# A change to a kernel

A Trainium2 kernel in Tile for eight cores. Each change is traced through the code before it is run; then its result is given, and at the end why.

## The inputs

From the reference program:

~~~python
D_MODEL = 1024
BATCH = 1
SEQ = 1024
DEPTH = 1
CTX_LEN = 256
GRID_W = 64
N_MOD = 9
EPS = 1e-6
D_FF = 2816
ATTN_HEADS = 8
ATTN_KV_HEADS = 2
HEAD_DIM = 64
ROPE_AXIS_DIM = HEAD_DIM // 2
ROPE_THETA = 10000.0
BLOCK_Q = 128
GLA_HEADS = 4
GLA_DK = 64
GLA_DV = 128
GLA_RANK = 16
GLA_GATE_NORM = 16.0
GLA_CHUNK = 64
ATTN_Q_W = ATTN_HEADS * HEAD_DIM
ATTN_KV_W = ATTN_KV_HEADS * HEAD_DIM
GLA_K_W = GLA_HEADS * GLA_DK
GLA_V_W = GLA_HEADS * GLA_DV
N_BRANCH = 2
IN_SIZES = (ATTN_Q_W, ATTN_KV_W, ATTN_KV_W, GLA_K_W, GLA_K_W, GLA_V_W, GLA_V_W, 2 * GLA_RANK, N_BRANCH * D_MODEL)
IN_SPLITS = tuple(int(v) for v in np.cumsum(IN_SIZES)[:-1])
IN_WIDTH = int(sum(IN_SIZES))
kernel_name = "hybrid_gqa_gla_macaron_dit_layer"
_drawn_inputs = setup_float32
def setup_float32(seed: int = 0) -> dict:
    key = jax.random.key(0)
    ks = jax.random.split(key, 19)
    def nrm(k, shape, scale):
        return jax.random.normal(k, shape, jnp.float32) * scale
    D = D_MODEL
    return {
        "x": nrm(ks[0], (BATCH, SEQ, D), 1.0),
        "c": nrm(ks[1], (BATCH, D), 1.0),
        "ctx": nrm(ks[2], (BATCH, CTX_LEN, D), 1.0),
        "c_ctx": nrm(ks[3], (D,), 1.0),
        "w_mod": nrm(ks[4], (DEPTH, D, N_MOD * D), 0.5 * D ** -0.5),
        "b_mod": nrm(ks[5], (DEPTH, N_MOD * D), 0.02),
        "g_norm": 1.0 + nrm(ks[6], (DEPTH, 3, D), 0.02),
        "w_ffn_up": nrm(ks[7], (DEPTH, 2, D, 2 * D_FF), D ** -0.5),
        "w_ffn_down": nrm(ks[8], (DEPTH, 2, D_FF, D), D_FF ** -0.5),
        "w_in": nrm(ks[9], (DEPTH, D, IN_WIDTH), D ** -0.5),
        "g_q": 1.0 + nrm(ks[10], (DEPTH, HEAD_DIM), 0.02),
        "g_k": 1.0 + nrm(ks[11], (DEPTH, HEAD_DIM), 0.02),
        "w_decay": nrm(ks[12], (DEPTH, 2, GLA_RANK, GLA_K_W), GLA_RANK ** -0.5),
        "b_decay": nrm(ks[13], (DEPTH, 2, GLA_K_W), 0.1),
        "g_gla": 1.0 + nrm(ks[14], (DEPTH, GLA_DV), 0.02),
        "w_branch": nrm(ks[15], (DEPTH, N_BRANCH, ATTN_Q_W, D), ATTN_Q_W ** -0.5),
        "b_gate": nrm(ks[16], (DEPTH, N_BRANCH * D), 0.1),
        "w_out": nrm(ks[17], (DEPTH, D, D), D ** -0.5),
        "g_final": 1.0 + nrm(ks[18], (D,), 0.02),
    }
def setup_float32(seed=0):
    import zlib
    import numpy as np
    out = dict(_drawn_inputs(seed))
    spreads = {}
    factors = {'ctx': 5.422,
     'c_ctx': 4.585,
     'b_mod': 3.422,
     'g_norm': 8.0,
     'g_q': 8.0,
     'g_k': 8.0,
     'w_decay': 2.808,
     'b_decay': 8.0,
     'g_gla': 8.0,
     'b_gate': 8.0,
     'g_final': 2.904}
    for name, (base, spread) in spreads.items():
        noise = np.random.default_rng([zlib.crc32(name.encode()), seed]).standard_normal(out[name].shape)
        drawn = base * np.exp(spread * noise) if base else spread * noise
        out[name] = __import__('jax').numpy.asarray(drawn.astype(out[name].dtype))
    for name, factor in factors.items():
        out[name] = (out[name] * factor).astype(out[name].dtype)
    return out
def setup_inputs():
    return {k: jnp.asarray(v).astype(jnp.bfloat16) for k, v in setup_float32(0).items()}
~~~

## The kernel

This version passes the check below. Parts that the changes do not touch are left out, as marked.

~~~python
import contextlib
import itertools
import numpy as np
import ml_dtypes
import concourse.bass as bass
import concourse.tile as tile
from concourse import mybir
from concourse.replica_groups import get_cc_xor_peer_info
AF = mybir.ActivationFunctionType
OP = mybir.AluOpType
F32 = mybir.dt.float32
BF = mybir.dt.bfloat16
U8 = mybir.dt.uint8
AX = mybir.AxisListType
EPS = 1e-6
TOK = ("core_a", "core_b", "hbm")
G8 = [list(range(8))]
def input_shard_spec():
    return {
        "x": (None, ("core_a", "core_b"), None),
        "ctx": (None, ("core_a", "core_b"), None),
        "w_ffn_down": (None, None, "hbm", None),
    }
# ... lines 24 to 45 left out
        same = (i[:, None] // B) == (i[None, :] // B)
# ... lines 47 to 58 left out
def bc(ap, n, axis):
    a = ap.unsqueeze(axis)
    s = list(a.shape)
    s[axis] = n
    return a.to_broadcast(s)
def kernel(tc: tile.TileContext, ins: dict, outs: list) -> None:
    nc = tc.nc
    V, S, P, T = nc.vector, nc.scalar, nc.gpsimd, nc.tensor
# ... lines 67 to 70 left out
    SYNC = mybir.DependencyInfo(mybir.DependencyClass.Sync, mybir.DependencyReason.DATA)
    NOSYNC = mybir.DependencyInfo(mybir.DependencyClass.NoSync, mybir.DependencyReason.DATA)
    def order(first, then):
        tc.add_manual_dep(then.ins, first.ins.name, NOSYNC, reason="engine order")
    def table(name, after):
        t = S.preload_act_table_set(name)
        if after is not None:
            order(after, t)
        return t
    es = contextlib.ExitStack()
    with es:
        cp = es.enter_context(tc.tile_pool(name="const", bufs=1))
        ap0 = es.enter_context(tc.tile_pool(name="acts", bufs=1))
        wp = es.enter_context(tc.tile_pool(name="wts", bufs=8))
        phase = contextlib.ExitStack()
        es.enter_context(phase)
        def pools(tag):
            phase.close()
            return (phase.enter_context(tc.tile_pool(name="pa_" + tag, bufs=1, reuse_waits="tile")),
                    phase.enter_context(tc.tile_pool(name="wk_" + tag, bufs=2, reuse_waits="tile")))
        ap_, wk = pools("a")
        def mm(out, lhsT, rhs, start, stop, **kw):
            return T.matmul(out, lhsT, rhs, start=start, stop=stop, **kw)
        def mmk(out, lhsT, rhs, start, stop):
            return T.matmul(out, lhsT, rhs, start=start, stop=stop, skip_group_check=True)
        cpk = cp.tile([128, 3, 128], BF, name="cpk")
# ... lines 97 to 99 left out
        cr = cp.tile([42, 128], BF, name="cr")
# ... lines 101 to 104 left out
        wmA = ap_.tile([128, 8, 256], BF, name="wmA")
# ... lines 106 to 108 left out
        xs = ap_.tile([128, 2, 1024], BF, name="xs")
        cs = ap_.tile([64, 1024], BF, name="cs")
# ... lines 111 to 114 left out
        pr = cp.tile([33, 128], BF, name="pr")
        chain = []
        holds = []
        def wload(src, hold=None, eng=V):
            t = wp.tile([128, 4096], BF, tag="w")
            a, b = src.shape[1], src.shape[2]
            v = t[:, 0:a * b].rearrange("p (a b) -> p a b", a=a)
            if hold is not None:
                holds.append(eng.tensor_copy(t[0:1, 0:1], hold))
            dma = nc.sync.dma_start(out=v, in_=src)
            if len(chain) >= 2:
                tc.add_manual_dep(dma.ins, chain[-2].ins.name, SYNC, reason="at most two weight loads in flight")
            chain.append(dma)
            return v
        wup = [ins["w_ffn_up"][0, n].rearrange("(kt p) c -> p kt c", p=128) for n in range(2)]
        wdn = [ins["w_ffn_down"][0, n].rearrange("(ft p) d -> p ft d", p=128) for n in range(2)]
        UPS = [[(0, 2), (2, 3), (5, 3), (8, 3)], [(0, 4), (4, 4), (8, 3)]]
        DN = [(0, 4), (4, 4), (8, 3)]
        def upload(n, ci, hold=None, off=(0, 2816), eng=V):
            f0, nf = UPS[n][ci]
            return [wload(wup[n][:, :, bass.ds(half * 1408 + (o + f0 * 128), nf * 128)], hold, eng) for o in off]
        def pair_send(dst, src):
            with tc.collective(replica_groups=G8, alternate_barrier_sems=True, shared_outs=[dst], sems=1) as cc:
                (recv,) = cc.sems
                for arm in tc.SwitchCoreId([mybir.EngineType.Pool], n=128):
                    to = get_cc_xor_peer_info(arm.logical, 1)
                    cc.remote_dma(dst, src, remote_sem=recv, pid=to.peer_pid, routing_id=to.peer_routing_id,
                                  dma_engine_mask=to.peer_dma_mask)
                    cc.wait_inc(recv, bin(get_cc_xor_peer_info(arm.logical ^ 1, 1).peer_dma_mask).count("1"), acquire=[dst])
        ld1 = {0: []}
        for o in (0, 2816):
            t = wp.tile([128, 4096], BF, tag="w")
            ld1[0].append(t[:, 0:2048].rearrange("p (a b) -> p a b", a=8))
        def first(i, k0):
            return nc.sync.dma_start(out=ld1[0][i][:, k0:k0 + 4, :],
                                     in_=wup[0][:, k0:k0 + 4, bass.ds(half * 1408 + i * 2816, 256)])
        first(0, 0)
        onesb = cp.tile([128, 128], BF, name="onesb")
        V.memset(onesb[:], 1.0)
        onesD = cp.tile([128, 128], BF, name="onesD")
        V.memset(onesD[:], 1.0 / 1024)
        epsc = cp.tile([128, 1], F32, name="epsc")
        V.memset(epsc[:], EPS)
        identf = cp.tile([128, 128], F32, name="identf")
        V.tensor_copy(identf[:], identb)
        def rsq(out, x, scale, pre=None):
            a = S.activation(out, x, AF.Ln, scale=scale, bias=epsc[0:x.shape[0], 0:1])
            if pre is not None:
                order(pre, a)
            return S.activation(out, out, AF.Exp, scale=-0.5)
        prc = cp.tile([128, 57], F32, name="prc")
        modA = cp.tile([128, 2, 16], F32, name="modA")
        modB = cp.tile([128, 2, 56], F32, name="modB")
        bA = cp.tile([128, 2], F32, name="bA")
        sc = cp.tile([128, 2, 8], BF, name="sc")
        h0 = ap_.tile([128, 8, 160], BF, name="h0")
        def mcol(i, v):
            return modA[:, v, i * 8:(i + 1) * 8] if i < 2 else modB[:, v, (i - 2) * 8:(i - 1) * 8]
        def modpart(pp, w, nm, bias, out, tag):
            mp = pp.tile([128, nm, 2], F32, tag="st", bufs=2, name="mp" + tag)
# ... lines 175 to 177 left out
            mrow = ap_.tile([128, 2, nm], F32, name="mrow" + tag)
# ... lines 179 to 183 left out
            every = ap_.tile([128, 8, 2 * nm], F32, name="every" + tag)
# ... lines 185 to 188 left out
            def finish():
                V.tensor_copy(out[:].rearrange("p v (r m) -> p r v m", m=nm), every[:].rearrange("p r (v m) -> p r v m", v=2))
            return every, finish
        gs = cp.tile([128, 3, 2, 8], F32, name="gs")
        def mkgs(n):
            for v in range(2):
                V.scalar_tensor_tensor(gs[:, n, v, :], mcol(3 * n + 1, v), 1.0, prc[:, n * 8:(n + 1) * 8], OP.add, OP.mult)
        def modulate(wk, src, rs, n, Tk, out):
            for k in range(8):
                xh = wk.tile([128, Tk], F32, tag="xh", bufs=3)
                V.scalar_tensor_tensor(xh[:, 0:128], src[:, k, 0:128], gs[:, n, 0, k:k + 1], rs[:, 0:128], OP.mult, OP.mult)
                a = S.activation(out[:, k, 0:128], xh[:, 0:128], AF.Identity, bias=mcol(3 * n, 0)[:, k:k + 1])
                if Tk > 128:
                    V.scalar_tensor_tensor(xh[:, 128:Tk], src[:, k, 128:Tk], gs[:, n, 1, k:k + 1], rs[:, 128:Tk], OP.mult, OP.mult)
                    P.tensor_scalar(out[:, k, 128:Tk], xh[:, 128:Tk], mcol(3 * n, 1)[:, k:k + 1], None, OP.add)
            return a
        def glu(wk, pa, pb, act, f, sl):
            t = wk.tile([128, 320], F32, tag="sl", bufs=3, name="sl")
            w = t[:, 0:pa.shape[1]]
            a = S.activation(w, pa, AF.Silu)
            V.tensor_tensor(act[:, f, sl], w, pb, OP.mult)
            return a
        def fill(pp, n, tag, bufs):
            t = pp.tile([128, 512], F32, tag=tag, bufs=bufs, name="fill")
            for _ in range(n):
                mm(t[:], identb, wLw[:, 0:4, :].rearrange("p a b -> p (a b)"), True, True)
        def down(wk, pp, n, Tk, act, snd, rcv, part, own, fin, lag, consts=None, nb=5):
            wd = [wload(wdn[n][:, f0:f0 + nf, :], n3b[0:1, 0, 7, 0:1] if n and f0 == 0 else None) for f0, nf in DN]
            if consts is not None:
                consts()
            for d in range(8):
                pd = pp.tile([128, Tk], F32, tag="u", bufs=nb, name="pd")
                for f in range(11):
                    mm(pd[:], wd[f // 4][:, f % 4, d * 128:(d + 1) * 128], act[:, f, Tk:2 * Tk], f == 0, f == 10)
                part(d, pd[:], snd[:, d, :])
            pair_send(rcv[:], snd[:])
            with tc.manual_schedule(engines={mybir.EngineType.PE}):
                for d in range(8 + lag):
                    if d < 8:
                        acc = pp.tile([128, Tk], F32, tag="u", bufs=nb, name="acc")
                        for f in range(11):
                            mm(acc[:], wd[f // 4][:, f % 4, d * 128:(d + 1) * 128], act[:, f, 0:Tk], f == 0, f == 10)
                        own(d, acc[:])
                    if d >= lag:
                        fin(d - lag, rcv[:, d - lag, :])
        n1 = ap_.tile([128, 8, 320], BF, name="n1")
        act1 = ap_.tile([128, 11, 320], BF, name="act1")
        snd1 = ap_.tile([128, 8, 160], BF, name="snd1")
        rcv1 = ap_.tile([128, 8, 160], BF, name="rcv1")
        h1 = ap0.tile([128, 8, 160], F32, name="h1")
        n2 = ap0.tile([128, 8, 160], BF, name="n2")
        hg = cp.tile([128, 2, 8], F32, name="hg")
        with tc.psum_pool(name="ps1", bufs=1) as pp:
            with tc.manual_schedule(engines={mybir.EngineType.PE, mybir.EngineType.DVE, mybir.EngineType.Activation}):
                table("silu_and_others", None)
                ss = wk.tile([128, 3, 2], F32, tag="ss", bufs=1)
                V.memset(ss[:], 0.5)
                pt = pp.tile([128, 128], BF, tag="st", bufs=2, name="pt")
# ... lines 247 to 251 left out
                warm = pp.tile([128, 384], F32, tag="u", bufs=6, name="warm")
                def heat(n):
                    for _ in range(n):
                        mm(warm[:], identb, cpk[:].rearrange("p a b -> p (a b)"), True, True)
                heat(5)
                evA, finA = modpart(pp, lambda k, m: wmA[:, k, m * 128:(m + 1) * 128], 2, bA[:], modA, "A")
                for c in (1, 2, 3):
                    ld1[c] = upload(0, c, evA[0:1, 0, 0:1], eng=P)
                heat(1)
                xts = []
                for k in range(8):
                    if k % 3 == 0:
                        xts.append(pp.tile([128, 3, 320], BF, tag="u", bufs=6, name="xt"))
                for o in range(2):
                    for k in range(8):
                        T.transpose(xts[k // 3][:, k % 3, o * 128:o * 128 + 128], xs[:, o, k * 128:(k + 1) * 128], identb)
                for k in range(8):
                    T.transpose(xts[k // 3][:, k % 3, 256:320], cs[:, k * 128:(k + 1) * 128], identb[0:64, 0:64])
                heat(3)
                jk = wk.tile([128, 512], BF, tag="jk", bufs=2)
                jk2 = wk.tile([128, 512], BF, tag="jk", bufs=2)
                for j, s_ in enumerate((xs[:, 0, :], xs[:, 1, :], cs[:])):
                    n = s_.shape[0]
                    S.activation(jk[0:n], s_[:, 0:512], AF.Square, accum_out=ss[0:n, j, 0:1])
                    V.scalar_tensor_tensor(jk2[0:n], s_[:, 512:1024], 1.0, s_[:, 512:1024], OP.mult, OP.mult, accum_out=ss[0:n, j, 1:2])
# ... lines 277 to 279 left out
                n1p = ap_.tile([128, 8, 322], BF, name="n1p")
                rs1 = wk.tile([128, 3], F32, tag="rs1", bufs=1)
                def scaledtok(k):
                    xt = xts[k // 3][:, k % 3, :]
                    for v, sl in ((0, slice(0, 256)), (1, slice(256, 320))):
                        if k > 2:
                            V.tensor_scalar(n1p[:, k, sl], xt[:, sl], gs[:, 0, v, k:k + 1], None, OP.mult)
                        else:
                            S.activation(n1p[:, k, sl], xt[:, sl], AF.Copy, scale=gs[:, 0, v, k:k + 1])
# ... lines 289 to 295 left out
                ssh = wk.tile([128, 2, 3], BF, tag="ssh", bufs=1)
                ssf = wk.tile([128, 2, 3], F32, tag="ssf", bufs=1)
# ... lines 298 to 300 left out
                dg1 = wk.tile([128, 3, 2, 128], BF, tag="dg1", bufs=1)
# ... lines 302 to 304 left out
                for j in range(3):
                    nk = min(3, 8 - 3 * j)
                    S.copy(h0[:, 3 * j:3 * j + nk, 0:128], xts[j][:, 0:nk, 0:128])
                    V.tensor_copy(h0[:, 3 * j:3 * j + nk, 128:160], xts[j][:, 0:nk, 256:288])
                w = ld1[0]
                ps0 = [[pp.tile([128, 322], F32, tag="st" if fi * ab else "u", bufs=2 if fi * ab else 6, name="u")
                        for ab in range(2)] for fi in range(2)]
                rsp = pp.tile([128, 320], F32, tag="st", bufs=2, name="rsp")
                for k in (0, 3, 1, 2, 4, 5, 6, 7):
                    for fi in range(2):
                        for ab in range(2):
                            mm(ps0[fi][ab][:], w[ab][:, k, fi * 128:(fi + 1) * 128], n1p[:, k, :], k == 0, k == 7)
                    if k == 4:
                        for b in range(3):
                            n = 128 if b < 2 else 64
                            for i in range(2):
                                mm(rsp[:, b * 128:b * 128 + n], onesb[0:n, :], dg1[0:n, b, i, 0:n], i == 0, i == 1)
                rsb = wk.tile([128, 320], F32, tag="rsb", bufs=1)
                V.tensor_copy(rsb[:], rsp[:])
            def glu0(psa, psb, f):
                ws = wk.tile([128, 2, 2], F32, tag="ws", bufs=2)
                V.tensor_copy(ws[:, 0], psa[:, 320:322])
                V.tensor_copy(ws[:, 1], psb[:, 320:322])
                ta, tb = [wk.tile([128, 320], F32, tag="ta", bufs=4, name="ta") for _ in range(2)]
                V.tensor_tensor(ta[:], psa[:, 0:320], rsb[:], OP.mult)
                V.tensor_tensor(tb[:], psb[:, 0:320], rsb[:], OP.mult)
                av = act1[:, f, :].rearrange("p (o t) -> p o t", o=2)
                for v, (sl, dl) in enumerate(((slice(0, 256), slice(0, 128)), (slice(256, 320), slice(128, 160)))):
                    S.activation(ta[:, sl], ta[:, sl], AF.Silu, bias=ws[:, 0, v:v + 1])
                    a3, b3 = [t[:, sl].rearrange("p (o t) -> p o t", o=2) for t in (ta, tb)]
                    V.scalar_tensor_tensor(av[:, :, dl], b3, ws[:, 1, v:v + 1], a3, OP.add, OP.mult)
            for k in range(8):
                xt = xts[k // 3][:, k % 3, :]
                xh = wk.tile([128, 320], F32, tag="xh1", bufs=4, name="xh")
# ... lines 339 to 344 left out
            def const(arr, dt, name):
                h = nc.inline_tensor(arr, name=name)
                t = cp.tile(list(arr.shape), dt, name=name + "_sb")
                return t, h
# ... lines 349 to 351 left out
            ropet = cp.tile([128, 2, 128], F32, name="ropet")
            smh = nc.inline_tensor(smask, name="smask")
            smt = cp.tile([128, 4, 16], F32, name="smt")
            ggla = cp.tile([128, 128], BF, name="ggla")
            wdec = cp.tile([33, 2, 256], BF, name="wdec")
            order(last, P.memset(wdec[:], 0.0))
            rst = cp.tile([128, 4, 160], F32, name="rst")
# ... lines 359 to 361 left out
            rst2 = cp.tile([128, 4, 16], F32, name="rst2")
            order(last, P.memset(rst2[:], 1.0))
            P.memset(rst2[:, :, 0:1], 0.0)
            kva = ap0.tile([128, 8, 640], BF, name="kva")
            order(last, P.memset(kva[64:128, :, :], 1.0))
            qz = ap0.tile([128, 2, 2, 2, 128], BF, name="qz")
            order(last, P.memset(qz[:], 0.0))
            kc = ap0.tile([128, 2, 256], BF, name="kc")
            order(last, P.memset(kc[64:128, :, :], 1.0))
            vA = ap0.tile([128, 10, 2, 192], BF, name="vA")
            order(last, P.memset(vA[:], 1.0))
            wLw = cp.tile([128, 8, 128], BF, name="wLw")
            ident4 = cp.tile([128, 128, 4], BF, name="ident4")
            order(last, P.tensor_copy(ident4[:], bc(identb, 4, 2)))
            def late(out, in_, after=None):
                order(after or chain[-1], nc.sync.dma_start(out=out, in_=in_))
            def early_consts():
                late(out=pr[0:16, :], in_=ins["b_gate"][0, :].rearrange("(a b) -> a b", b=128))
                for i, g in enumerate(("g_q", "g_k")):
                    for j in range(2):
                        late(out=pr[16 + i:17 + i, j * 64:j * 64 + 64], in_=ins[g][0:1, :])
                late(out=pr[18:26, :], in_=ins["g_final"][:].rearrange("(a b) -> a b", b=128))
                late(out=pr[26:33, :], in_=ins["b_mod"][:, bass.ds(pid * 896 + 2048, 896)].rearrange("o (a b) -> (o a) b", b=128))
            def late_consts():
                late(out=mskt[:], in_=mskh[:])
                late(out=bdt[:], in_=bdh[:])
                late(out=ggla[:], in_=ins["g_gla"][0:1, :].to_broadcast([128, 128]))
                late(out=wdec[0:16, 0, :], in_=ins["w_decay"][0, 0])
                late(out=wdec[16:32, 1, :], in_=ins["w_decay"][0, 1])
                late(out=wdec[32:33, :, :], in_=ins["b_decay"][:, :, :])
                late(out=ropet[:].rearrange("p a b -> p (a b)"),
                                  in_=roph[bass.ds(pid, 1), :, :, :].rearrange("o p a b -> (o p) (a b)"))
                late(out=smt[:].rearrange("p a b -> p (a b)"),
                                  in_=smh[bass.ds(pid, 1), :, :].rearrange("o a b -> o (a b)").to_broadcast([128, 64]))
                late(out=wLw[:], in_=ins["w_in"][0].rearrange("(kt p) c -> p kt c", p=128)[:, :, 2304:2432])
            fin = []
            def between(ci):
                if ci == 0:
                    fin.append([wload(wmv[:, k0:k0 + 4, bass.ds(pid * 896 + 2048, 896)], act1[0:1, 0, 0:1]) for k0 in (0, 4)])
                    early_consts()
                if ci == 1:
                    pt2 = pp.tile([128, 128], BF, tag="st", bufs=2, name="pt2")
                    T.transpose(pt2[:, 0:33], pr[:, :], identb[0:33, 0:33])
                    V.tensor_copy(prc[:, 24:57], pt2[:, 0:33])
                if ci == 2:
                    fin.append(modpart(pp, lambda k, m: fin[0][k // 4][:, k % 4, m * 128:(m + 1) * 128], 7, prc[:, 50:57], modB, "B"))
            last = None
            for ci, (f0, nf) in enumerate(UPS[0]):
                w = ld1[ci] if ci in ld1 else upload(0, ci)
                if ci == 0:
                    for fi in range(2):
                        glu0(ps0[fi][0], ps0[fi][1], fi)
                else:
                    for fi in range(nf):
                        early = f0 + fi == 2
                        src = n1p if early else n1
                        ps = [pp.tile([128, src.shape[2]], F32, tag="u", bufs=6, name="u") for _ in range(2)]
                        for ab in range(2):
                            for k in range(8):
                                mm(ps[ab][:], w[ab][:, k, fi * 128:(fi + 1) * 128], src[:, k, :], k == 0, k == 7)
                        if early:
                            glu0(ps[0], ps[1], 2)
                            continue
                        last = glu(wk, ps[0][:], ps[1][:], act1, f0 + fi, slice(0, 320))
                between(ci)
            fin[1][1]()
            mkgs(1)
            mkgs(2)
            for v in range(2):
                V.tensor_scalar(hg[:, v, :], mcol(2, v), 0.5, None, OP.mult)
            pre = table("natural_log_exp_and_others", last)
        wi = ins["w_in"][0].rearrange("(kt p) c -> p kt c", p=128)
        hgs = ap_.tile([128, 8, 160], F32, name="hgs")
        n2p = ap_.tile([128, 8, 162], BF, name="n2p")
        V.tensor_copy(n2p[:, :, 160], mcol(3, 0))
        V.tensor_copy(n2p[:, :, 161], mcol(3, 1))
        h2 = ap0.tile([128, 8, 128], F32, name="h2")
        h2f = h2[:].rearrange("p a b -> p (a b)")
        kf = h2f[:, 0:160]
        vf = h2f[:, 160:480].rearrange("p (a b) -> p a b", a=2)
        gf = h2f[:, 480:960].rearrange("p (a b) -> p a b", a=3)
        wsh = cp.tile([128, 7, 2], F32, name="wsh")
        low = ap0.tile([33, 160], BF, name="low")
        V.memset(low[32:33, :], 1.0)
        with tc.psum_pool(name="ps1b", bufs=1) as pp:
            st2 = pp.tile([128, 160], F32, tag="st", bufs=1, name="st2")
            sq2 = []
            def scaled(d, out, in_, g):
                if d % 2:
                    S.activation(out, in_, AF.Copy, scale=g)
                else:
                    V.tensor_scalar(out, in_, g, None, OP.mult)
            def part1(d, a, out):
                scaled(d, out[:, 0:128], a[:, 0:128], hg[:, 0, d:d + 1])
                scaled(d, out[:, 128:160], a[:, 128:160], hg[:, 1, d:d + 1])
            def own1(d, a):
                V.scalar_tensor_tensor(h1[:, d, 0:128], a[:, 0:128], hg[:, 0, d:d + 1], h0[:, d, 0:128], OP.mult, OP.add)
                V.scalar_tensor_tensor(h1[:, d, 128:160], a[:, 128:160], hg[:, 1, d:d + 1], h0[:, d, 128:160], OP.mult, OP.add)
            def stat2(d):
                mm(st2[:], onesD[:], sq2[d][:], d == 0, d == 7)
            def fin1(d, r):
                V.tensor_tensor(h1[:, d, :], h1[:, d, :], r, OP.add)
                sq2.append(wk.tile([128, 160], BF, tag="sqd", bufs=5, name="sq"))
                S.activation(sq2[d][:], h1[:, d, :], AF.Square)
                for v, sl in ((0, slice(0, 128)), (1, slice(128, 160))):
                    P.tensor_scalar(hgs[:, d, sl], h1[:, d, sl], gs[:, 1, v, d:d + 1], None, OP.mult)
                S.copy(n2p[:, d, 0:160], hgs[:, d, :])
                if d < 4:
                    stat2(d)
            down(wk, pp, 0, 160, act1, snd1, rcv1, part1, own1, fin1, 4, late_consts, nb=4)
            wA = wload(wi[:, :, 512:1024])
            wB = wload(wi[:, :, 1024:1280])
            pa_ = pp.tile([128, 3, 162], F32, name="pkv")
            pb_ = pp.tile([128, 3, 162], F32, name="pqk")
            pl = pp.tile([128, 162], F32, name="pl")
            with tc.manual_schedule(engines={mybir.EngineType.PE}):
                for k in range(8):
                    for j in range(2):
                        mmk(pa_[:, j, :], wA[:, k, j * 128:(j + 1) * 128], n2p[:, k, :], k == 0 and j == 0, k == 7)
                    mm(pl[:], wLw[:, k, :], n2p[:, k, :], k == 0, k == 7)
                    mmk(pa_[:, 2, :], wB[:, k, 0:128], n2p[:, k, :], False, k == 7)
                    mmk(pb_[:, 0, :], wB[:, k, 128:256], n2p[:, k, :], k == 0, k == 7)
                    for j in range(2):
                        mmk(pb_[:, 1 + j, :], wA[:, k, 256 + j * 128:384 + j * 128], n2p[:, k, :], False, k == 7)
                    for d in {0: (4,), 1: (5, 6), 2: (7,)}.get(k, ()):
                        stat2(d)
            rs2 = ap0.tile([128, 160], F32, name="rs2")
            rsq(rs2[:], st2[:], 1.0, pre)
            for k in range(8):
                xh = wk.tile([128, 160], F32, tag="xh", bufs=3)
# ... lines 492 to 494 left out
            LAT, CTX = slice(0, 128), slice(128, 160)
# ... lines 496 to 501 left out
            lw = wk.tile([32, 160], F32, tag="lw", bufs=1)
# ... lines 503 to 507 left out
        ap_, wk = pools("b")
        kvp = ap_.tile([64, 2, 2, 160], BF, name="kvp")
        stp = ap_.tile([128, 520], F32, name="stp")
        stpb = stp[:, 0:512].bitcast(BF)
        sta = ap_.tile([128, 8, 520], F32, name="sta")
        QK = ap_.tile([128, 2, 2, 160], BF, name="QK")
        gvl = ap_.tile([128, 512], BF, name="gvl")
        gvc = ap_.tile([32, 512], BF, name="gvc")
        qT = ap_.tile([128, 2, 4, 128], BF, name="qT")
        P.memset(qT[64:128], 0.0)
        A = ap_.tile([128, 2, 2, 128], BF, name="A")
        sgg = ap_.tile([128, 512], F32, name="sgg")
        gates = ap_.tile([128, 16, 128], BF, name="gates")
        aT = ap_.tile([128, 4, 128], BF, name="aT")
        glT = ap_.tile([128, 4, 128], BF, name="glT")
        mT = ap_.tile([128, 8, 128], BF, name="mT")
        with tc.psum_pool(name="ps2", bufs=1) as pp, tc.manual_schedule(engines={mybir.EngineType.PE}):
            def tt(shape=(128, 512), dt=F32, name="t", tag="f"):
                return pp.tile(list(shape), dt, tag=tag, bufs=2, name=name)
            def hn_sq(src, n, tag):
                sq = wk.tile([128, n], BF, tag="hsq" + tag, bufs=1)
                S.activation(sq[:], src, AF.Square)
                return sq
            def hn_st(sq, n):
                st = tt((128, n), name="st")
                mm(st[:], blkb, sq[:], True, True)
                return st
            def hn_out(src, st, n, gcol, tag):
                t = wk.tile([128, n], F32, tag="hrs" + tag, bufs=1)
                ex = rsq(t[:], st[:], 1.0 / 64)
                o = wk.tile([128, n], BF, tag=tag, bufs=1)
                V.scalar_tensor_tensor(o[:], src, gcol, t[:], OP.mult, OP.mult)
                return o, ex
            def adv(g, n=None):
                for _ in (itertools.islice(g, n) if n else g):
                    pass
# ... lines 544 to 546 left out
            def wgate(c4, hold=None):
                return wload(wi[:, :, 2336 + c4 * 512:2336 + (c4 + 1) * 512], hold)
# ... lines 549 to 551 left out
            def qmm():
                for p_ in range(4):
                    for k in range(8):
                        mm(pQ[:, p_, :], wQ[:, k, p_ * 128:(p_ + 1) * 128], n2[:, k, 0:128], k == 0, k == 7)
                    yield
            def longmm(out, lhs, w):
                for k in range(8):
                    mm(out, lhs(k), w[:, k, :], k == 0, k == 7)
                    yield
            q_ = qmm()
            adv(q_, 1)
            stk = hn_st(sqk, 160)
            kn, kx = hn_out(kf, stk, 160, prc[:, 41:42], "kn")
            adv(q_, 2)
            prt = tt((128, 128), name="prt")
            mm(prt[:], rotb, kn[:, 0:128], True, True)
            t1 = wk.tile([128, 128], F32, tag="t1", bufs=1)
            V.tensor_tensor(t1[:], kn[:, 0:128], ropet[:, 0, :], OP.mult)
            t2 = wk.tile([128, 128], F32, tag="t2", bufs=1)
            V.tensor_tensor(t2[:], prt[:], ropet[:, 1, :], OP.mult)
            for g in range(2):
                sl = slice(g * 64, g * 64 + 64)
                for v, ts in enumerate((LAT, CTX)):
                    P.tensor_scalar(kvp[:, 1, g, ts], vf[sl, 0, ts], wsh[sl, 1, v:v + 1], None, OP.add)
                S.copy(kvp[:, 0, g, 128:160], kn[sl, 128:160])
                V.tensor_tensor(kvp[:, 0, g, 0:128], t1[sl, :], t2[sl, :], OP.add)
            with tc.collective(replica_groups=G8, alternate_barrier_sems=True, shared_outs=[kva[0:64]], sems=1) as cc:
                (recv,) = cc.sems
                inc = cc.remote_dma_broadcast_einops(kva[0:64], kvp[:].rearrange("p a b c -> p (a b c)"), remote_sem=recv,
                                                     repeat="R p f -> S p R f")
                cc.wait_inc(recv, inc, acquire=[kva[0:64]])
            adv(q_)
            la = ap_.tile([128, 4, 160], F32, name="la")
            mn = ap_.tile([128, 4, 160], F32, name="mn")
            for d in range(2):
                pz = tt((128, 2, 160), name="pz", tag="s2")
                for pr_ in range(2):
                    mm(pz[:, pr_, :], wdec[:, d, pr_ * 128:(pr_ + 1) * 128], low[:], True, True)
                S.activation(la[:, 2 * d:2 * d + 2, :], pz[:], AF.Abs)
                V.tensor_scalar(mn[:, 2 * d:2 * d + 2, :], pz[:], 0.0, None, OP.min)
            pv = tt(name="pv", tag="s1")
            v_ = longmm(pv[:], lambda k: n2[:, k, 0:128], wC)
            pQf = pQ[:].rearrange("p a b -> p (a b)")
# ... lines 595 to 601 left out
            G = ap_.tile([128, 4, 160], F32, name="G")
# ... lines 603 to 615 left out
            q1 = wk.tile([128, 4, 128], F32, tag="q1", bufs=1)
            V.tensor_tensor(q1[:], qn[:].rearrange("p (a b) -> p a b", a=4), bc(ropet[:, 0, :], 4, 1), OP.mult)
            q2 = wk.tile([128, 4, 128], F32, tag="q2", bufs=1)
# ... lines 619 to 627 left out
            for j in range(2):
                P.tensor_scalar(QK[:, 0, j, 0:128], gf[:, 1 + j, 0:128], wsh[:, 4 + j, 0:1], 0.125, OP.add, OP.mult)
            FX = mn
            V.tensor_copy(FX[:, 0:2, :], G[:, 0:2, :])
            V.tensor_tensor(FX[:, 2:4, :], G[:, 2:4, :], la[:, 2:4, :], OP.subtract)
            L = stp[:, 512:520].rearrange("p (a b) -> p a b", a=2)
            V.tensor_copy(L[:, 0, :], G[:, :, 127])
            V.tensor_copy(L[:, 1, :], G[:, :, 159])
            Ls = wk.tile([128, 2, 4], F32, tag="Ls", bufs=1)
            V.tensor_scalar(Ls[:], L, 1.0 / 16, None, OP.mult)
            pg = tt(name="pg", tag="po")
            adv(longmm(pg[:], lambda k: n2[:, k, 0:128], wG))
            hb = cp.tile([128, 16], F32, name="hb")
            V.tensor_scalar(hb[:], prc[:, 24:40], 0.5, None, OP.mult)
            tas = []
            def gate(c4):
                w = wgs[c4]
                for fp in range(2):
                    pgt = tt((128, 2, 128), name="pgt", tag="s2")
                    for fi in range(2):
                        for k in range(8):
                            f = fp * 2 + fi
# ... lines 650 to 658 left out
            E = wk.tile([128, 2, 2, 160], F32, tag="E", bufs=1)
# ... lines 660 to 663 left out
            kS = wk.tile([128, 2, 2, 160], BF, tag="kS", bufs=1)
            for d in (1, 0):
                V.tensor_tensor(kS[:, d], QK[:, 1], E[:, d], OP.mult)
            kN = wk.tile([128, 4, 128], BF, tag="kN", bufs=1)
            kNc = wk.tile([32, 4, 128], BF, tag="kNc", bufs=1)
            def ktrans():
                pT = tt((128, 4, 128), BF, name="pT")
                pTc = tt((32, 4, 128), BF, name="pTc")
                for d in (1, 0):
                    for pr_ in range(2):
                        T.transpose(pT[:, d * 2 + pr_, :], kS[:, d, pr_, 0:128], identb)
                        T.transpose(pTc[:, d * 2 + pr_, :], kS[:, d, pr_, 128:160], identb)
                V.tensor_copy(kN[:], pT[:])
                V.tensor_copy(kNc[:], pTc[:])
            kvv = kva[:].rearrange("p r (a g t) -> p r a g t", a=2, g=2)
            vc = wk.tile([64, 2, 256], BF, tag="vc", bufs=1)
# ... lines 680 to 682 left out
            def vtrans(t5):
                pv_ = tt((128, 5, 2, 64), BF, name="pv", tag="po")
                for tj in range(5):
                    t = t5 * 5 + tj
                    for g in range(2):
                        src = kvv[0:64, t, 1, g, 0:128] if t < 8 else vc[:, g, (t - 8) * 128:(t - 7) * 128]
                        T.transpose(pv_[:, tj, g, :], src, identb[0:64, 0:64])
                S.copy(vA[:, t5 * 5:t5 * 5 + 5, :, 64:128], pv_[:])
            mxc = wk.tile([128, 8, 3], F32, tag="mxc", bufs=1)
            mx = wk.tile([128, 8], F32, tag="mx", bufs=1)
# ... lines 693 to 707 left out
            def pass2(g):
                po = pp.tile([128, 2, 2, 128], F32, tag="po", bufs=2, name="po")
                qg = qT[:, g].rearrange("p a b -> p (a b)")
                pes = {}
                for t in range(11):
                    if t < 10:
# ... lines 714 to 716 left out
                        pes[t] = wk.tile([128, 4, 128], BF, tag="pe", bufs=3, name="pe")
# ... lines 718 to 724 left out
                rcs = [wk.tile([128, 2, 128], F32, tag="rc%d" % e, bufs=1, name="rc") for e in range(2)]
# ... lines 726 to 731 left out
            EQ = wk.tile([128, 2, 2, 128], F32, tag="EQ", bufs=1)
            def level(lv):
                B = 128 >> lv
                h = B // 2
                pa = [tt((128, 2, 128)) for _ in range(2)]
                if B > 1:
                    D = wk.tile([128, 4, 128], F32, tag="D", bufs=4)
# ... lines 739 to 742 left out
                    Ex = wk.tile([128, 4, 128], BF, tag="Ex")
# ... lines 744 to 746 left out
                    LV = wk.tile([128, 4, 128], BF, tag="LV")
                    Lv = LV[:].rearrange("p a (n b) -> p a n b", b=B)
                    Qv = QK[:].rearrange("p a b t -> p (a b) t")[:, :, 0:128].rearrange("p a (n b) -> p a n b", b=B)
                    W = P if lv > 2 else V
# ... lines 751 to 754 left out
                else:
                    q2x = wk.tile([128, 2, 128], BF, tag="q2x", bufs=1)
# ... lines 757 to 769 left out
            def pg_(n):
                for _ in range(n):
                    adv(p0, 1)
                    adv(g123, 1)
# ... lines 774 to 790 left out
            th = wk.tile([128, 512], F32, tag="th", bufs=1)
# ... lines 792 to 827 left out
            Lq = wk.tile([128, 4, 16], F32, tag="Lq", bufs=1)
# ... lines 829 to 831 left out
            Pq = wk.tile([128, 4, 16], F32, tag="Pq", bufs=1)
# ... lines 833 to 836 left out
            cf = wk.tile([128, 4, 16], F32, tag="cf", bufs=1)
            S.activation(cf[:], Lq[:], AF.Exp, scale=1.0 / 16)
            cfb = wk.tile([128, 4, 16], BF, tag="cfb", bufs=1)
# ... lines 840 to 842 left out
            def comb():
                for i in range(4):
                    for s0 in range(0, 16, 4):
                        dg = wk.tile([128, 128, 4], BF, tag="dg", bufs=4)
                        V.tensor_tensor(dg[:], ident4[:], bc(cfb[:, i, s0:s0 + 4], 128, 1), OP.mult)
                        for s_ in range(s0, s0 + 4):
                            sg = (1 if s_ < 8 else 0) if i < 2 else (0 if s_ < 8 else 1)
                            mm(S0p[:, i, :], dg[:, :, s_ - s0], stv[:, s_ % 8, sg, i, :], s_ == 0, s_ == 15)
                        yield
# ... lines 852 to 869 left out
            S0 = wk.tile([128, 4, 128], BF, tag="S0", bufs=1)
# ... lines 871 to 878 left out
            gss = wk.tile([128, 4], F32, tag="gss", bufs=1)
            gjk = wk.tile([128, 4, 128], BF, tag="gjk", bufs=1)
# ... lines 881 to 883 left out
            gn = wk.tile([128, 4, 128], BF, tag="gn", bufs=1)
# ... lines 885 to 887 left out
            def ya(k, *hfs):
                for hf in hfs or range(2):
                    for dd in range(4):
                        d = hf * 4 + dd
                        mmk(pya[hf][:, dd, :], wbr[0][:, k, d * 128:(d + 1) * 128], aT[:, k, :], k == 0 and dd == 0, k == 3)
            def ygla():
# ... lines 894 to 898 left out
                for hf in range(2):
# ... lines 900 to 904 left out
                    m = wk.tile([128, 4, 128], BF, tag="m", bufs=4, name="m1")
# ... lines 906 to 923 left out
            for hf in range(2):
                m = wk.tile([128, 4, 128], BF, tag="m", bufs=4, name="m0")
                V.scalar_tensor_tensor(m[:], gates[:, hf * 4:hf * 4 + 4, :], 1.0, pya[hf][:], OP.add, OP.mult)
                V.tensor_tensor(mT[:, hf * 4:hf * 4 + 4, :], m1s[hf][:], m[:], OP.add)
            hm = cp.tile([128, 8], F32, name="hm")
            V.tensor_scalar(hm[:], mcol(5, 0), 0.5, None, OP.mult)
            st3 = pp.tile([128, 128], F32, tag="s1", bufs=2, name="st3")
            pws = []
            sqs = []
            def stat(d):
                mm(st3[:], onesD[:], sqs[d][:], d == 0, d == 7)
            def pwmm(d, ks):
                if len(pws) == d:
                    pws.append(tt((128, 128), name="pw", tag=("po", "s2", "f")[d % 3]))
                for k in ks:
                    mm(pws[d][:], wo[k // 4][:, k % 4, d * 128:(d + 1) * 128], mT[:, k, :], k == 0, k == 7)
            for d in range(3):
                pwmm(d, range(4))
            for d in range(8):
                pwmm(d, range(4 if d < 3 else 0, 8))
                V.scalar_tensor_tensor(h2[:, d, :], pws[d][:], hm[:, d:d + 1], h1[:, d, 0:128], OP.mult, OP.add)
                sq = wk.tile([128, 128], BF, tag="sqd", bufs=4)
# ... lines 946 to 954 left out
            rs3 = cp.tile([128, 128], F32, name="rs3")
            rsq(rs3[:], st3[:], 1.0)
        ap_, wk = pools("c")
        act2 = ap_.tile([128, 11, 256], BF, name="act2")
        n3b = ap_.tile([128, 2, 8, 128], BF, name="n3b")
        n3 = n3b[:, 0]
        snd2 = ap_.tile([128, 8, 128], BF, name="snd2")
        rcv2 = ap_.tile([128, 8, 128], BF, name="rcv2")
        oa = ap_.tile([128, 2, 8, 512], BF, name="oa")
        hg2 = cp.tile([128, 8], F32, name="hg2")
        V.tensor_scalar(hg2[:], mcol(8, 0), 0.5, None, OP.mult)
        with tc.psum_pool(name="ps5", bufs=1) as pp:
# ... lines 967 to 969 left out
            def part2(d, a, out):
                scaled(d, out, a, hg2[:, d:d + 1])
            h3p = ap_.tile([128, 8, 128], F32, name="h3p")
            def own2(d, a):
                V.scalar_tensor_tensor(h3p[:, d, :], a, hg2[:, d:d + 1], h2[:, d, :], OP.mult, OP.add)
            def tail2(d):
                ssp, pso = fin2
                sq, hT = hts[d]
                mm(ssp[:], sq[:], onesb[:, 0:1], d == 0, d == 7)
                T.transpose(pso[d // 4][:, (d % 4) * 128:(d % 4 + 1) * 128], hT[:], identf[:])
            hts = []
            def fin2_(d, r):
                if d == 0:
                    fin2.append(pp.tile([128, 1], F32, name="ssp"))
                    fin2.append([pp.tile([128, 512], F32, name="pso%d" % i) for i in range(2)])
                h3 = wk.tile([128, 128], F32, tag="h3", bufs=3)
                V.tensor_tensor(h3[:], h3p[:, d, :], r, OP.add)
                sq = wk.tile([128, 128], BF, tag="sq", bufs=3)
# ... lines 988 to 993 left out
                hT = wk.tile([128, 128], F32, tag="hT", bufs=3)
# ... lines 995 to 1001 left out
            for ci, (f0, nf) in enumerate(UPS[1]):
                w = upload(1, ci)
                for o, sl in ((0, slice(0, 128)), (1, slice(128, 256))) if ci == 0 else ((None, slice(0, 256)),):
                    for fi in range(nf):
                        ps = pp.tile([128, 2, sl.stop - sl.start], F32, tag="u", bufs=5, name="u")
# ... lines 1007 to 1013 left out
            rf = wk.tile([128, 1], F32, tag="rf", bufs=1)
            ssp, pso = fin2
            rsq(rf[:], ssp[:], 1.0 / 1024, pre)
            ob = ap_.tile([128, 1024], BF, name="ob")
# ... lines 1018 to 1038 left out
~~~

## The check

Each version is built for the chip and then run in the instruction-level simulator with its race detector on. The run must end, and the outputs must be finite and agree with the reference within bounds. A version can fail by a data race, a semaphore race, a deadlock, NaN or inf, wrong values, a read of memory that it has not written, or a refusal by the build. The simulator fills memory that was never written with NaN and refuses most reads of bytes that still belong to an earlier tile. Tile gives a tile its slot at its first write; tiles of one tag take their slots in the order in which the code first writes them, while other ready work may be reordered; a deadlock over slots is found when the kernel is built. The race detector takes semaphore waits and drains, with what follows from them, as order. Queue order serves between TensorE's matmuls and transposes, except in the row-tile case below; on another engine it does not order a compute instruction's write after an earlier compute instruction's read, whatever the distance. It also counts as data races, when nothing orders them, two engines on one PSUM bank and 32-partition quadrant, reads included; two matmuls from different row tiles of one tiling mode into one bank and quadrant; and two Pool instructions in which different Q7 cores both read or both write the same 16 partitions, the cores being counted from each operand's start partition. A wait on an engine's compute instruction covers its earlier compute instructions. Most reads of SBUF or PSUM bytes last written under another tensor's name are refused, padding included.

## Change 1, to the kernel above

~~~diff
--- before.py
+++ after.py
@@ -249,7 +249,7 @@
                 V.tensor_copy(bA[:], pt[:, 16:18])
                 V.tensor_copy(prc[:, 0:24], pt[:, 18:42])
                 table("natural_log_exp_and_others", None)
-                warm = pp.tile([128, 384], F32, tag="u", bufs=6, name="warm")
+                warm = pp.tile([128, 384], F32, tag="st", bufs=2, name="warm")
                 def heat(n):
                     for _ in range(n):
                         mm(warm[:], identb, cpk[:].rearrange("p a b -> p (a b)"), True, True)
@@ -261,7 +261,7 @@
                 xts = []
                 for k in range(8):
                     if k % 3 == 0:
-                        xts.append(pp.tile([128, 3, 320], BF, tag="u", bufs=6, name="xt"))
+                        xts.append(pp.tile([128, 3, 320], BF, tag=("pa", "pb", "u")[k // 3], bufs=(1, 1, 4)[k // 3], name="xt"))
                 for o in range(2):
                     for k in range(8):
                         T.transpose(xts[k // 3][:, k % 3, o * 128:o * 128 + 128], xs[:, o, k * 128:(k + 1) * 128], identb)
@@ -307,7 +307,7 @@
                     S.copy(h0[:, 3 * j:3 * j + nk, 0:128], xts[j][:, 0:nk, 0:128])
                     V.tensor_copy(h0[:, 3 * j:3 * j + nk, 128:160], xts[j][:, 0:nk, 256:288])
                 w = ld1[0]
-                ps0 = [[pp.tile([128, 322], F32, tag="st" if fi * ab else "u", bufs=2 if fi * ab else 6, name="u")
+                ps0 = [[pp.tile([128, 322], F32, tag="st" if fi * ab else "u", bufs=2 if fi * ab else 4, name="u")
                         for ab in range(2)] for fi in range(2)]
                 rsp = pp.tile([128, 320], F32, tag="st", bufs=2, name="rsp")
                 for k in (0, 3, 1, 2, 4, 5, 6, 7):
@@ -415,7 +415,7 @@
                     for fi in range(nf):
                         early = f0 + fi == 2
                         src = n1p if early else n1
-                        ps = [pp.tile([128, src.shape[2]], F32, tag="u", bufs=6, name="u") for _ in range(2)]
+                        ps = [pp.tile([128, src.shape[2]], F32, tag="u", bufs=4, name="u") for _ in range(2)]
                         for ab in range(2):
                             for k in range(8):
                                 mm(ps[ab][:], w[ab][:, k, fi * 128:(fi + 1) * 128], src[:, k, :], k == 0, k == 7)
@@ -430,21 +430,20 @@
             for v in range(2):
                 V.tensor_scalar(hg[:, v, :], mcol(2, v), 0.5, None, OP.mult)
             pre = table("natural_log_exp_and_others", last)
-        wi = ins["w_in"][0].rearrange("(kt p) c -> p kt c", p=128)
-        hgs = ap_.tile([128, 8, 160], F32, name="hgs")
-        n2p = ap_.tile([128, 8, 162], BF, name="n2p")
-        V.tensor_copy(n2p[:, :, 160], mcol(3, 0))
-        V.tensor_copy(n2p[:, :, 161], mcol(3, 1))
-        h2 = ap0.tile([128, 8, 128], F32, name="h2")
-        h2f = h2[:].rearrange("p a b -> p (a b)")
-        kf = h2f[:, 0:160]
-        vf = h2f[:, 160:480].rearrange("p (a b) -> p a b", a=2)
-        gf = h2f[:, 480:960].rearrange("p (a b) -> p a b", a=3)
-        wsh = cp.tile([128, 7, 2], F32, name="wsh")
-        low = ap0.tile([33, 160], BF, name="low")
-        V.memset(low[32:33, :], 1.0)
-        with tc.psum_pool(name="ps1b", bufs=1) as pp:
-            st2 = pp.tile([128, 160], F32, tag="st", bufs=1, name="st2")
+            wi = ins["w_in"][0].rearrange("(kt p) c -> p kt c", p=128)
+            hgs = ap_.tile([128, 8, 160], F32, name="hgs")
+            n2p = ap_.tile([128, 8, 162], BF, name="n2p")
+            V.tensor_copy(n2p[:, :, 160], mcol(3, 0))
+            V.tensor_copy(n2p[:, :, 161], mcol(3, 1))
+            h2 = ap0.tile([128, 8, 128], F32, name="h2")
+            h2f = h2[:].rearrange("p a b -> p (a b)")
+            kf = h2f[:, 0:160]
+            vf = h2f[:, 160:480].rearrange("p (a b) -> p a b", a=2)
+            gf = h2f[:, 480:960].rearrange("p (a b) -> p a b", a=3)
+            wsh = cp.tile([128, 7, 2], F32, name="wsh")
+            low = ap0.tile([33, 160], BF, name="low")
+            V.memset(low[32:33, :], 1.0)
+            st2 = pp.tile([128, 160], F32, tag="st", bufs=2, name="st2")
             sq2 = []
             def scaled(d, out, in_, g):
                 if d % 2:
@@ -464,16 +463,19 @@
                 sq2.append(wk.tile([128, 160], BF, tag="sqd", bufs=5, name="sq"))
                 S.activation(sq2[d][:], h1[:, d, :], AF.Square)
                 for v, sl in ((0, slice(0, 128)), (1, slice(128, 160))):
-                    P.tensor_scalar(hgs[:, d, sl], h1[:, d, sl], gs[:, 1, v, d:d + 1], None, OP.mult)
-                S.copy(n2p[:, d, 0:160], hgs[:, d, :])
+                    V.tensor_scalar(n2p[:, d, sl], h1[:, d, sl], gs[:, 1, v, d:d + 1], None, OP.mult)
+                    if d % 2:
+                        S.activation(hgs[:, d, sl], h1[:, d, sl], AF.Copy, scale=gs[:, 1, v, d:d + 1])
+                    else:
+                        P.tensor_scalar(hgs[:, d, sl], h1[:, d, sl], gs[:, 1, v, d:d + 1], None, OP.mult)
                 if d < 4:
                     stat2(d)
             down(wk, pp, 0, 160, act1, snd1, rcv1, part1, own1, fin1, 4, late_consts, nb=4)
             wA = wload(wi[:, :, 512:1024])
             wB = wload(wi[:, :, 1024:1280])
-            pa_ = pp.tile([128, 3, 162], F32, name="pkv")
-            pb_ = pp.tile([128, 3, 162], F32, name="pqk")
-            pl = pp.tile([128, 162], F32, name="pl")
+            pa_ = pp.tile([128, 3, 162], F32, tag="pa", name="pkv")
+            pb_ = pp.tile([128, 3, 162], F32, tag="pb", name="pqk")
+            pl = pp.tile([128, 162], F32, tag="st", bufs=2, name="pl")
             with tc.manual_schedule(engines={mybir.EngineType.PE}):
                 for k in range(8):
                     for j in range(2):
@@ -514,7 +516,6 @@
         gvl = ap_.tile([128, 512], BF, name="gvl")
         gvc = ap_.tile([32, 512], BF, name="gvc")
         qT = ap_.tile([128, 2, 4, 128], BF, name="qT")
-        P.memset(qT[64:128], 0.0)
         A = ap_.tile([128, 2, 2, 128], BF, name="A")
         sgg = ap_.tile([128, 512], F32, name="sgg")
         gates = ap_.tile([128, 16, 128], BF, name="gates")
@@ -528,8 +529,10 @@
                 sq = wk.tile([128, n], BF, tag="hsq" + tag, bufs=1)
                 S.activation(sq[:], src, AF.Square)
                 return sq
-            def hn_st(sq, n):
-                st = tt((128, n), name="st")
+            stk0 = tt((128, 160), name="st")
+            pg = tt(name="pg", tag="po")
+            def hn_st(sq, n, st=None):
+                st = st or tt((128, n), name="st")
                 mm(st[:], blkb, sq[:], True, True)
                 return st
             def hn_out(src, st, n, gcol, tag):
@@ -560,7 +563,7 @@
                     yield
             q_ = qmm()
             adv(q_, 1)
-            stk = hn_st(sqk, 160)
+            stk = hn_st(sqk, 160, stk0)
             kn, kx = hn_out(kf, stk, 160, prc[:, 41:42], "kn")
             adv(q_, 2)
             prt = tt((128, 128), name="prt")
@@ -572,7 +575,7 @@
             for g in range(2):
                 sl = slice(g * 64, g * 64 + 64)
                 for v, ts in enumerate((LAT, CTX)):
-                    P.tensor_scalar(kvp[:, 1, g, ts], vf[sl, 0, ts], wsh[sl, 1, v:v + 1], None, OP.add)
+                    S.activation(kvp[:, 1, g, ts], vf[sl, 0, ts], AF.Identity, bias=wsh[sl, 1, v:v + 1])
                 S.copy(kvp[:, 0, g, 128:160], kn[sl, 128:160])
                 V.tensor_tensor(kvp[:, 0, g, 0:128], t1[sl, :], t2[sl, :], OP.add)
             with tc.collective(replica_groups=G8, alternate_barrier_sems=True, shared_outs=[kva[0:64]], sems=1) as cc:
@@ -581,6 +584,7 @@
                                                      repeat="R p f -> S p R f")
                 cc.wait_inc(recv, inc, acquire=[kva[0:64]])
             adv(q_)
+            P.memset(qT[64:128], 0.0)
             la = ap_.tile([128, 4, 160], F32, name="la")
             mn = ap_.tile([128, 4, 160], F32, name="mn")
             for d in range(2):
@@ -635,7 +639,6 @@
             V.tensor_copy(L[:, 1, :], G[:, :, 159])
             Ls = wk.tile([128, 2, 4], F32, tag="Ls", bufs=1)
             V.tensor_scalar(Ls[:], L, 1.0 / 16, None, OP.mult)
-            pg = tt(name="pg", tag="po")
             adv(longmm(pg[:], lambda k: n2[:, k, 0:128], wG))
             hb = cp.tile([128, 16], F32, name="hb")
             V.tensor_scalar(hb[:], prc[:, 24:40], 0.5, None, OP.mult)
~~~

### Trace

1. The diff, hunk by hunk.
- Hunk 1: `warm` moves from tag "u" (6) to "st" (2) in `ps1`.
- Hunk 2: the three `xt` tiles move from "u" to "pa" (1), "pb" (1) and "u" (4).
- Hunks 3 and 4: `ps0` and the up-projection `ps` use "u" with 4 buffers.
- Hunk 5: the `ps1b` pool disappears, and its body moves inside `ps1`; `st2` is in "st" with 2.
- Hunk 6: `fin1` writes `n2p` on VectorE from `h1`; `hgs` goes to ScalarE for odd d and Pool for even d. `pa_`, `pb_`, `pl` get tags "pa", "pb", "st".
- Hunks 7 and 10: `P.memset(qT[64:128], 0.0)` moves from the pool's setup to after the kva collective and `adv(q_)`.
- Hunks 8 and 9: `stk0` and `pg` are created early; `hn_st` takes an optional tile.
- Hunk 10 also: the v half of `kvp` is written by `S.activation` instead of Pool.
- Hunk 11: the old `pg` creation goes.

2. PSUM total in `ps1`: st 2 + u 4 + pa 1 + pb 1 = 8 banks, which the Trainium skill gives as the whole of a partition. Tile sizes: `warm` 384·4 = 1536 B, `xt` 3·320·2 = 1920 B, `pa_` 3·162·4 = 1944 B, `ps0` 322·4 = 1288 B; each is within 2048 B. `down(..., nb=4)` asks for "u" with 4, which agrees with the tag. `pa_` and `pb_` give no bufs and take the pool's 1. The sum closes.

3. Do the "st" slots block? First writes run `pt`, `warm`, `mpA`. `pt` holds slot 0, `warm` slot 1. `mpA` needs `pt` released: its last printed readers, `V.tensor_copy(bA[:], pt[:, 16:18])` and `V.tensor_copy(prc[:, 0:24], pt[:, 18:42])`, stand before the heats, and DVE follows code order there. `warm` stays live through `heat(3)`, after the transposes, and nothing printed between `mpA` and that heat opens another "st" tile. Lines 277 to 304 are partly left out and may open a statistics tile; one such tile beside `warm` fits. Then `ps0[1][1]` and `rsp` need both slots. `warm` needs no reader and ends with its last matmul. No printed heat follows `ps0`, and the statistics must be read before `dg1` exists, ahead of the `rsp` matmul at k == 4. No printed cycle.

4. Do the "u" slots block? `xts[2]` takes one. `ps0` has `fi * ab` nonzero only for [1][1], so three tiles take the other three. Total 4. The next "u" pair is for f = 2 in chunk 1; it needs two releases. `glu0(ps0[0][0], ps0[0][1], 0)` comes earlier in code and reads both into SBUF, needing only `rsb`, which came from `rsp` in "st". So two slots come free without chunk 1. For f = 3 the matmuls need `n1`, made in the k loop over `xts`, already written by the transposes. `xts[2]` then goes free too. A middle trip, f = 5: two tiles in use, two being drained by `glu`. The last trip, f = 10, hands its slots to `pd`. The `down` loop: `pd` d = 0..7 uses one slot each and is drained by `part`; `acc` by `own`. Four slots rotate with no held tile. Closed.

5. Does "pa"/"pb" reuse wait on itself? `xts[0]`, `xts[1]` last serve the h0 copies, `scaledtok` and the `n1` loop, all before the ci loop. `pa_` is first written after `down`. The wait is on work that needs nothing from `pa_`.

6. `pt2`, `mpB`, `st2`, `pl` follow in "st". `pt2` is drained by `V.tensor_copy(prc[:, 24:57], pt2[:, 0:33])`; `mpB` inside modpart (partly left out), whose result `finish` consumes before `mkgs(1)`. `st2` opens at `fin1(0)` through `stat2(0)` and stays to `rsq(rs2[:], st2[:], 1.0, pre)`. `pl` opens at k = 0 of the next loop and takes the other slot. Both stay live together, two of two, and no later printed "st" tile exists in `ps1`. `stat2` for 4 to 7 is interleaved with `pl` but lies in another bank, so the start flag of `pl` at k = 0 cannot clear `st2`'s bits. Closed.

7. Do recycled banks keep wrong bits? `pa_` starts with `k == 0 and j == 0`, clearing the bits of the whole bank; j = 1 and index 2 then find clear bits and overwrite. `pb_[:, 0, :]` starts first, with 1 + j following it. Transposes left in those banks by `xt` do not matter. All 162 columns of all three groups are written before reading.

8. `fin1`: for d = 0, V adds `r` to `h1`, ScalarE squares it, V scales columns 0:128 and 128:160 into `n2p`, Pool writes `hgs`. For d = 5 ScalarE writes `hgs` with `AF.Copy` and a pointer scale, the form `scaled` uses. Every operand is SBUF, so Pool is legal. Columns 160 and 161 of `n2p` are written earlier by the two copies. Does the value change? The product is rounded to bf16 once in both forms. `hgs` is fully covered for every d: both `sl` slices, either branch. Cross-engine order comes from Tile's tracking. The `hgs` reader lies in left-out lines 492 to 494 and sees the same tile.

9. The indentation move: `wi`, `h2f`, `st2` and the helpers keep the kernel's scope. `between` uses `pp` while it is still `ps1`, and `fin` the list is not rebound before its last use. `pre` is created before `rsq` uses it.

10. `kvp` on ScalarE: input `vf[sl, 0, ts]` and bias `wsh[sl, 1, v:v + 1]` both start at partition 0 or 64; output starts at 0. The neighbouring `S.copy(kvp[:, 0, g, 128:160], kn[sl, 128:160])` makes the same move. Is Identity the right function? It gives in + bias, matching the old add, and it is already used with a bias in `modulate`. The slices 0:128 and 128:160 for both g fill the half the broadcast reads. `vf` lives in `h2`; later V writes to `h2` wait on this read as a tracked dependency.

11. `qT` memset now follows the collective in the code. Could the collective need `qT`? It sends only `kvp`, built from `kn`, `t1`, `t2`, `vf` and `wsh`, so no cycle. Could a reader or a writer of rows 64 to 127 precede it? Every printed use, `qg` in `pass2`, comes later; the printed q rotation `q1` is also later. Lines 544 to 551 are partly left out and define weight loads and helpers; nothing printed there names `qT`. Closed on printed lines.

12. `stk0` and `pg`: slots come at first write. `stk0` is first written by the same `mm(st[:], blkb, ...)` as before, and `pg` by the same `longmm`, so the "f" and "po" orders do not move. `st = st or tt(...)` tests a tile's truth; a non-empty tile should be true. Even a false result would only build an ordinary tile in the same place.

13. Weighing. No printed line gives a fault. The riskiest new access is `pl` sharing "st" with `st2` while both accumulate; two slots and separate banks close it. Next is `warm` in "st" over lines left out, where a two-tile overlap with a later heat would deadlock, though nothing printed shows it. A pass is forecast.

Verdict before the run: it passes the check (chance of passing: 86 in 100).

### Result

The version passed the check.

## Why change 1 passed

A near version deadlocked:

~~~text
concourse.bass_interp.DeadlockException: Deadlock detected!
Tile xt_221 (needed by I-224, InstMatmult from kernel.py::267) is waiting for a slot of tag 'pa' of pool 'ps1' (bufs=1); all of that tag's slots are held by warm_166.
If the tiles on a line above must be live at the same time, raise bufs= for their tag or give some of them another tag.
Core 0, ins I-225, InstMatmult from kernel.py::267 deadlocked waiting for instruction I-224, InstMatmult from kernel.py::267 to start in instruction I-225
Core 0, ins I-226, InstMatmult from kernel.py::267 deadlocked waiting for instruction I-225, InstMatmult from kernel.py::267 to start in instruction I-226
[cut]
~~~

From that version to this one:

~~~diff
--- before.py
+++ after.py
@@ -250,5 +250,5 @@
                 V.tensor_copy(prc[:, 0:24], pt[:, 18:42])
                 table("natural_log_exp_and_others", None)
-                warm = pp.tile([128, 384], F32, tag="pa", name="warm")
+                warm = pp.tile([128, 384], F32, tag="st", bufs=2, name="warm")
                 def heat(n):
                     for _ in range(n):
~~~

The decisive place is where `warm` lives. `heat(5)` writes it first, and `heat(3)` still writes it after the `xt` transposes, with TensorE under `manual_schedule`. Its slot is therefore free only after those transposes. In this version `warm` has `tag="st", bufs=2`, while `xts[0]`, `xts[1]` and `xts[2]` take "pa", "pb" and "u", so no transpose waits for `warm`. In "st", `pt` and `warm` hold the two slots; `mpA` needs only `pt` released, whose last printed readers are the copies to `bA` and `prc`.

The near version put `warm` in "pa", which has one slot. Its message names the pair: `xt_221`, needed by I-224, waits for a slot of 'pa' held by `warm_166`. The transpose waits for `warm` to be released, while `heat(3)`, the last user of `warm`, stands behind the transposes in TensorE's order. That second half is read from the code; the message's printed part names the slot holder and the following TensorE instructions.

The rule, from the message and the code: a one-slot tag cannot serve a new tile whose first write precedes the holder's last use on an engine held to code order. In the kernel before the change, "u" had 6 slots, enough for `warm` and all three `xt` tiles.

On a chip. No chip run of this version is shown, and a pass in the simulator leaves that open.

The trace in hindsight. Step 3 decided it: it has `warm` live through `heat(3)` after the transposes and finds no other printed "st" tile between. Step 1 is false in its count: "Hunks 7 and 10" should be 7 and 11 for the moved memset, and "Hunk 11: the old `pg` creation goes" is the twelfth hunk; the diff has 12. Step 3 rested on left-out lines around `dg1` and modpart, step 6 on modpart, step 8 on the `hgs` reader, step 11 on left-out lines, and step 12 on a guess about a tile's truth value. The pass settles the doubts about "st" slots and about `st or tt(...)` building.

To carry over. When tiles are moved between PSUM tags under a manual TensorE order, check for each one-slot tag that its holder's last use precedes the next tile's first write, counting late warm-up matmuls as uses.
